# A change to a kernel

A Trainium2 kernel in raw Bass. Each change is traced through the code before it is run; then its result is given, and at the end why.

## The inputs

From the reference program:

~~~python
D_MODEL = 1024
BATCH = 1
SEQ = 512
DEPTH = 2
DEC_BATCH = 8
DEC_SEQ = 16
PAST_LEN = 128
CHUNK = 64
N_A = DEPTH // 2
N_B = DEPTH - N_A
GLA_HEADS = 4
GLA_DK = D_MODEL // 2 // GLA_HEADS
GLA_DV = D_MODEL // GLA_HEADS
GLA_RANK = 16
GLA_TAU = 16.0
GLA_BLOCK = 16
QK_W = GLA_HEADS * GLA_DK
V_W = GLA_HEADS * GLA_DV
GLA_IN = 2 * QK_W + 2 * V_W + GLA_RANK
ATT_HEADS = 16
ATT_KV_HEADS = 2
ATT_GROUP = ATT_HEADS // ATT_KV_HEADS
HEAD_DIM = D_MODEL // ATT_HEADS
KV_W = ATT_KV_HEADS * HEAD_DIM
WINDOW = 128
D_FF = 2816
CONV_W = 3
EPS = 1e-6
kernel_name = 'yoco_gla_swa_sink_convffn_stream_step'
_drawn_inputs = setup_inputs
def setup_inputs(seed: int = 0) -> dict:
    key = jax.random.key(seed)
    ks = jax.random.split(key, 32)
    f32 = jnp.float32
    def nrm(k, shape, scale=1.0):
        return jax.random.normal(k, shape, f32) * scale
    win_rows = min(WINDOW, PAST_LEN)
    return {
        'x_prompt': nrm(ks[0], (BATCH, SEQ, D_MODEL)),
        'x_sample': nrm(ks[1], (DEC_BATCH, DEC_SEQ, D_MODEL)),
        'state_gla': nrm(ks[2], (N_A, DEC_BATCH, GLA_HEADS, GLA_DK, GLA_DV)),
        'cache_k': nrm(ks[3], (DEC_BATCH, win_rows, ATT_KV_HEADS, HEAD_DIM)),
        'cache_v': nrm(ks[4], (DEC_BATCH, win_rows, ATT_KV_HEADS, HEAD_DIM)),
        'state_ffn_conv': nrm(ks[5], (DEPTH, DEC_BATCH, CONV_W - 1, 2 * D_FF)),
        'norm_mix': 1.0 + nrm(ks[6], (DEPTH, D_MODEL), 0.05),
        'norm_ffn': 1.0 + nrm(ks[7], (DEPTH, D_MODEL), 0.05),
        'norm_kv': 1.0 + nrm(ks[8], (D_MODEL,), 0.05),
        'norm_final': 1.0 + nrm(ks[9], (D_MODEL,), 0.05),
        'gla_w_in': nrm(ks[10], (N_A, D_MODEL, GLA_IN), D_MODEL ** -0.5),
        'gla_w_g2': nrm(ks[11], (N_A, GLA_RANK, QK_W), GLA_RANK ** -0.5),
        'gla_b_g2': nrm(ks[12], (N_A, QK_W), 0.1),
        'gla_g_onorm': 1.0 + nrm(ks[13], (N_A, GLA_DV), 0.05),
        'gla_w_out': nrm(ks[14], (N_A, V_W, D_MODEL), V_W ** -0.5),
        'w_kv': nrm(ks[15], (D_MODEL, 2 * KV_W), D_MODEL ** -0.5),
        'att_w_q': nrm(ks[16], (N_B, D_MODEL, ATT_HEADS * HEAD_DIM), D_MODEL ** -0.5),
        'att_sinks': nrm(ks[17], (N_B, ATT_HEADS), 1.0),
        'att_w_o': nrm(ks[18], (N_B, ATT_HEADS * HEAD_DIM, D_MODEL), (ATT_HEADS * HEAD_DIM) ** -0.5),
        'ffn_w_up': nrm(ks[19], (DEPTH, D_MODEL, 2 * D_FF), D_MODEL ** -0.5),
        'ffn_conv_w': nrm(ks[20], (DEPTH, CONV_W, 2 * D_FF), CONV_W ** -0.5),
        'ffn_conv_b': nrm(ks[21], (DEPTH, 2 * D_FF), 0.02),
        'ffn_w_down': nrm(ks[22], (DEPTH, D_FF, D_MODEL), D_FF ** -0.5),
    }
def setup_inputs(seed=0):
    import zlib
    import numpy as np
    out = dict(_drawn_inputs(seed))
    spreads = {}
    factors = {'att_sinks': 8.0, 'ffn_conv_b': 2.986}
    for name, (base, spread) in spreads.items():
        noise = np.random.default_rng([zlib.crc32(name.encode()), seed]).standard_normal(out[name].shape)
        drawn = base * np.exp(spread * noise) if base else spread * noise
        out[name] = __import__('jax').numpy.asarray(drawn.astype(out[name].dtype))
    for name, factor in factors.items():
        out[name] = (out[name] * factor).astype(out[name].dtype)
    return out
~~~

## The kernel

This version passes the check below. Parts that the changes do not touch are left out, as marked.

~~~python
from contextlib import ExitStack
import concourse.bass as bass
from concourse import mybir
ALU = mybir.AluOpType
ACT = mybir.ActivationFunctionType
AX = mybir.AxisListType
F32 = mybir.dt.float32
F32R = mybir.dt.float32r
BF16 = mybir.dt.bfloat16
D = 1024
SEQ = 512
NS, SL = 8, 16
T = SEQ + NS * SL
KT = D // 128
TT = T // 128
HALF = T // 2
# ... lines 17 to 24 left out
NH, HD, KVH, WIN, CH = 16, 64, 2, 128, 64
EPS = 1e-6
def build(nc, A, O):
    ctx = ExitStack()
    with ctx:
# ... lines 30 to 45 left out
        def sem(name):
            return ctx.enter_context(nc.semaphore(name))
        x_area, xs_area = area(4 * KT * T), area(8 * KT * T)
        X = at("x_res", [128, KT, T], F32, x_area)
        XH = at("x_hi", [128, KT, T], F32R, xs_area)
        XL = at("x_lo", [128, KT, T], F32R, xs_area + 4 * KT * T)
# ... lines 52 to 62 left out
        RB = sb("rstd_cols", [128, T])
# ... lines 64 to 73 left out
        AT = sb("scores", [128, 2, 128])
# ... lines 75 to 84 left out
        SKR = sb("sinks_rows", [128, KVH])
# ... lines 86 to 98 left out
        QI = at("q_inter", [128, 2, SEQ], F32, d_area)
        QM = at("q_by_seq", [128, NS // 2, 2, 2 * SL], F32, d_area + 4096)
        S0 = at("seq_states", [128, NS, DV], F32, d_area + 8192)
# ... lines 102 to 111 left out
        LEV0 = at("gla_levels0", [128, 3, SEQ], F32, e_area + 6 * KT * T)
        LEV1 = at("gla_levels1", [128, 2, SEQ], F32, e_area + 6 * KT * T + 12 * SEQ)
        LEV1C = at("gla_levels1_last", [128, SEQ], F32, ss_area)
# ... lines 115 to 137 left out
        KCR = at("cache_k_rows", [128, NS, KVH, 2, HD], F32, e_area)
        P = at("probs", [128, 2, 4 * 3 * CH], F32, e_area)
        KTD = at("keys_cols", [128, KVH, SEQ], F32, e_area + 8192)
        VP = at("v_prompt", [128, TT - 1, KVH, HD], F32, e_area + 12288)
        QS = at("seq_queries", [128, NS, KVH, 4 * SL], F32, e_area + 14336)
        PTA = at("probs_cols_window", [128, 2, 512], F32, e_area + 18432)
        PTB = at("probs_cols_own", [128, 2, 512], F32, e_area + 22528)
        KCT = at("seq_keys_cols", [128, KVH, NS, WIN + SL], F32, e_area + 26624)
        QF = at("q_cols", [128, KT // 2, T // CH, 2, CH], F32, e_area + 35840)
        KD = at("keys_twice", [128, TT, KVH, 2, HD], F32, d_area)
        V4 = at("v_new_rows", [128, KVH, HD], F32, d_area + 5120)
        VN = at("v_new", [SL, NS, KVH, HD], F32, d_area + 6144)
        VC = at("cache_v", [128, NS, KVH, HD], F32, DRAW_AREA)
        VS = at("v_shifted", [128, TT - 1, KVH, HD], F32, k_area)
# ... lines 152 to 154 left out
        PS = ctx.enter_context(nc.psum_tensor("ps", [128, 8, 512], F32))
# ... lines 156 to 162 left out
        full = sem("full")
        free = sem("free")
        x_free = sem("x_free")
        hi_done = sem("hi_done")
        lo_done = sem("lo_done")
# ... lines 168 to 239 left out
        a_chain = sem("a_chain")
        a_sum = sem("a_sum")
        a_nm = sem("a_nm")
        a_ex = sem("a_ex")
        a_p = sem("a_p")
# ... lines 245 to 250 stand in the diff
        T_GL, T_KQ, T_VR, T_WO = 0, 2, 10, 26
        T_F = [34, 96]
        T_KV, T_AQ, T_AO = 78, 80, 88
        w_in = A["gla_w_in"][0]
        pieces = [(w_in, 2 * H * DK + 2 * H * DV)]
# ... lines 256 to 259 left out
        later.update({T_AQ // 2 + n: (A["att_w_q"][0], 256 * n) for n in range(4)})
        later.update({T_AO // 2 + n: (A["att_w_o"][0], 256 * n) for n in range(4)})
        U_C, U_X, U_RS, U_GL, U_KQ, U_Z = 0, 1, 9, 10, 12, 20
        X_SLOTS, RS_SLOT, GL_SLOT = (2, 3, 0), 2, 1
        U_OT, U_WO = 24, 29
# ... lines 265 to 271 stand in the diff
        XLF = [KT, 4 * KT]
        NORM_F = [1, 3]
        RC = [0, 2, 3, 5, 6]
        STATS_READ = [0, U_GL + 2, U_F[0] + 3, U_Q + 1]
        GO = [TT - 1] + list(range(TT - 1))
        STEPS = H * TT
        GROUPS = 2 * STEPS
        SC_B, TR_B, O_B, ST_B, VR_B = 2, 3, 5, (4, 6, 7), (0, 1)
        def group_end(n):
            if n < 0:
# ... lines 282 to 288 stand in the diff
        def unit(u, n=HALF):
            return PS[:, 2 * (u % 4):2 * (u % 4) + 2, 0:n]
        def halves(ap):
            return ap.rearrange("p (a b) -> p a b", a=2)
        def f32(ap):
            return ap.bitcast(F32)
        def round_tile(act, n0, i=0, inc=1):
            p0 = n0 // 2
            act.wait_ge(s_raw[p0 % 2], 16 * (p0 // 2 + 1) + 16 * i)
            half = (n0 % 2) * 128
            act.activation(WH[:, n0 % 4, :, :], WRAW[:, p0 % 2, :, half:half + 128],
                           ACT.Copy).then_inc(hi_done, inc)
        def rest_tile(v, n0, i=0, inc=1):
            p0 = n0 // 2
            half = (n0 % 2) * 128
            v.wait_ge(hi_done, n0 + 1 + 4 * i)
            v.tensor_tensor(WL[:, n0 % 4, :, :], WRAW[:, p0 % 2, :, half:half + 128],
                            f32(WH[:, n0 % 4, :, :]), ALU.subtract).then_inc(lo_done, inc)
        def fm_tile(pe, n0, u0, i=0, wstep=4, ustep=4, fresh=None, release=False):
            pe.wait_ge(lo_done, n0 + 1 + wstep * i)
            if u0 >= 4:
                pe.wait_ge(free, u0 - 3 + ustep * i)
            for k in range(KT):
                if fresh is not None:
                    pe.wait_ge(xl_done, fresh + k + 1)
                for a, (w, x) in enumerate(((WH, XH), (WH, XL), (WL, XH))):
                    for f in range(2):
                        mm = pe.matmul(PS[:, 2 * (u0 % 4) + f, 0:HALF], w[:, n0 % 4, k, :],
                                       x[:, k, f * HALF:(f + 1) * HALF],
                                       start=(k == 0 and a == 0), stop=(k == KT - 1 and a == 2))
                if release and k < KT - 1:
                    mm.then_inc(x_free, 1)
            mm.then_inc(full, 1)
        def fm_half(pe, n0, u0, f):
            for k in range(KT):
                for a, (w, x) in enumerate(((WH, XH), (WH, XL), (WL, XH))):
                    mm = pe.matmul(PS[:, 2 * (u0 % 4) + f, 0:HALF], w[:, n0 % 4, k, :],
                                   x[:, k, f * HALF:(f + 1) * HALF],
                                   start=(k == 0 and a == 0), stop=(k == KT - 1 and a == 2))
            return mm
        def tm_unit(pe, n0, u0, groups, i=0, fresh=None):
            pe.wait_ge(lo_done, n0 + 2 + 4 * i)
            pe.wait_ge(free, u0 - 3 + 8 * i)
            for f, t in enumerate(groups):
                for k in range(KT):
                    if fresh is not None:
                        pe.wait_ge(xl_done, fresh + k + 1)
                    for a, (x, w) in enumerate(((XH, WH), (XH, WL), (XL, WH))):
# ... lines 337 to 340 left out
        def stat_cols(pe, u, norm):
            pe.wait_ge(ss_done, (KT + 1) * norm)
            pe.wait_ge(free, u - 3)
            for f in range(2):
                mm = pe.matmul(PS[:, 2 * (u % 4) + f, 0:HALF], ones[:, :], SS[:, f * HALF:(f + 1) * HALF],
# ... lines 346 to 353 left out
        def root_cols(act, u):
            act.wait_ge(full, u + 1)
            act.activation(halves(RB[:, :]), unit(u), ACT.Sqrt, bias=eps[:, 0:1], scale=1.0 / D).then_inc(rt_sq, 1)
# ... lines 357 to 364 left out
        def invert(v, count):
            v.wait_ge(rt_sq, count + 1)
            v.reciprocal(RB[:, :], RB[:, :]).then_inc(rstd, 1)
        def round_x(act, k, vec):
            act.activation(XH[:, k, :], X[:, k, :], ACT.Copy, scale=NW[:, vec + k:vec + k + 1]).then_inc(xh_done, 1)
        def rest_x(v, k, vec, base):
            v.wait_ge(xh_done, base + k + 1)
            v.scalar_tensor_tensor(out=XL[:, k, :], in0=X[:, k, :], scalar=NW[:, vec + k:vec + k + 1],
                                   in1=f32(XH[:, k, :]), op0=ALU.mult, op1=ALU.subtract).then_inc(xl_done, 1)
# ... lines 374 to 379 left out
        def add_and_resplit(v, n0, u0, vec, base):
            for j in range(KT - 1):
                add_x(v, j, u0 + j)
                rest_tile(v, n0 + 4 + j)
# ... lines 384 to 387 left out
            rest_tile(v, n0 + 4 + KT - 1)
        def square_and_resplit(act, n0, u0, norm, vec):
            for j in range(KT - 1):
                act.wait_ge(full, u0 + j + 1)
                round_tile(act, n0 + 4 + j)
                act.wait_ge(free, u0 + j + 1)
                square_x(act, j, norm)
            for k in range(KT - 1):
                act.wait_ge(x_free, (KT - 1) * (n0 // T_AO) + k + 1)
# ... lines 397 to 400 left out
            round_tile(act, n0 + 4 + KT - 1)
# ... lines 402 to 409 left out
        def add_x(v, m, u0, i=0, ustep=12, inc=1):
            v.wait_ge(full, u0 + 1 + ustep * i)
            v.tensor_tensor(halves(X[:, m, :]), halves(X[:, m, :]), unit(u0), ALU.add).then_inc(free, inc)
# ... lines 413 to 419 left out
        def ffn_pe(pe, L):
            t0, u0 = T_F[L], U_F[L]
            def up(js, us, base, i0, i, first):
                for j, u in zip(js, us):
                    fm_tile(pe, t0 + 4 * i0 + j, u0 + base + u, i, 4, 12, fresh=XLF[L] if first and j == 0 else None)
                    if first and j == 0:
                        stat_cols(pe, u0 + 2, NORM_F[L])
            def down(base, us, i0, i):
                for m, u in enumerate(us):
# ... lines 429 to 433 left out
                    for k in range(2):
                        for a, (wt, y) in enumerate(((DH, YH), (DH, YL), (DL, YH))):
                            for f in range(2):
                                mm = pe.matmul(PS[:, 2 * (w % 4) + f, 0:HALF], wt[:, k, 128 * m:128 * m + 128],
                                               y[:, k, f * HALF:(f + 1) * HALF],
                                               start=(k == 0 and a == 0), stop=(k == 1 and a == 2))
                    mm.then_inc(full, 1)
            def last_down(base):
                n = NIT * (L + 1)
                for ms, k in ((range(4), 0), (range(4), 1), (range(4, 8), None)):
                    for m in ms:
# ... lines 445 to 449 left out
                        for kk in ([k] if k is not None else [0, 1]):
                            for a, (wt, y) in enumerate(((DH, YH), (DH, YL), (DL, YH))):
                                for f in range(2):
                                    mm = pe.matmul(PS[:, 2 * (w % 4) + f, 0:HALF], wt[:, kk, 128 * m:128 * m + 128],
# ... lines 454 to 490 left out
        def ffn_dve(v, L, last, nextvec, nextx):
            t0, u0 = T_F[L], U_F[L]
            def evac(j, u, i, i0, first):
# ... lines 494 to 510 left out
                v.tensor_tensor(UB[:, j, SEQ + 2:CW].rearrange("p (s c) -> p s c", s=NS)[:, :, 2:2 + SL],
                                PS[:, b + 1, nb:HALF].rearrange("p (s c) -> p s c", s=NS),
                                RB[:, SEQ:T].rearrange("p (s c) -> p s c", s=NS), ALU.mult).then_inc(free, inc)
            def tile_col(j, i0, i):
                return (FT if j >= 2 else 0) + j % 2 + 2 * i0 + 2 * i
            def conv_taps(j, i0, i):
# ... lines 517 to 519 left out
                v.scalar_tensor_tensor(out=CB[:, j, :], in0=UB[:, j, 1:1 + CC], scalar=CWT[:, 1, bass.ds(c, 1)],
                                       in1=CB[:, j, :], op0=ALU.mult, op1=ALU.add).then_inc(conv, 1)
                v.wait_ge(conv, 2 * n + 1 + 8 * i)
                v.scalar_tensor_tensor(out=CB[:, j, :], in0=UB[:, j, 2:2 + CC], scalar=CWT[:, 2, bass.ds(c, 1)],
                                       in1=CB[:, j, :], op0=ALU.mult, op1=ALU.add).then_inc(conv, 1)
            def gate(j, i0, i):
# ... lines 526 to 531 left out
                v.tensor_tensor(Y[:, j, SEQ:T].rearrange("p (s c) -> p s c", s=NS), a, b, ALU.mult).then_inc(y_done, 1)
            def rest_y(j, i0, i):
                n = 2 * (NIT * L + i0) + j
                v.wait_ge(yh, n + 1 + 2 * i)
                v.tensor_tensor(YL[:, j, :], Y[:, j, :], f32(YH[:, j, :]), ALU.subtract).then_inc(yl, 1)
            def rest_down(c, i0, i):
                v.wait_ge(dhi, 4 * (NIT * L + i0) + c + 1 + 4 * i)
                v.tensor_tensor(DL[:, :, 256 * c:256 * c + 256], DRAW[:, :, 256 * c:256 * c + 256],
                                f32(DH[:, :, 256 * c:256 * c + 256]), ALU.subtract).then_inc(dlo, 1)
# ... lines 541 to 609 left out
        def ffn_act(act, L, last, nextvec, nextnorm):
# ... lines 611 to 619 left out
            def round_y(j, i0, i):
                act.wait_ge(y_done, 2 * (NIT * L + i0) + j + 1 + 2 * i)
                act.activation(YH[:, j, :], Y[:, j, :], ACT.Copy).then_inc(yh, 1)
            def round_down(c, i0, i):
                act.activation(DH[:, :, 256 * c:256 * c + 256], DRAW[:, :, 256 * c:256 * c + 256],
                               ACT.Copy).then_inc(dhi, 1)
            def step(i0, i, first=False, ahead=True):
# ... lines 627 to 630 left out
                def tile_ahead(j, w):
                    if ahead:
                        act.wait_ge(full, w + 1 + 12 * i)
                        round_tile(act, t0 + 4 * i0 + j + 4, i)
# ... lines 635 to 671 left out
        def ffn_pool(pool, L):
            u0 = U_F[L]
            def gather(jj, w, i0, i):
# ... lines 675 to 677 left out
                pool.tensor_tensor(to[:, :, 0:2], UB[:, a, SEQ:SEQ + 2],
                                   ones[:, 0:4].rearrange("p (a r) -> p a r", a=2), ALU.mult)
                pool.tensor_tensor(to[:, :, 2:18].rearrange("p a (s r) -> p a s r", s=NS),
                                   UB[:, a, SEQ + 2:CW].rearrange("p a (s c) -> p a s c", s=NS)[:, :, :, SL:SL + 2],
                                   ones[:, 0:4 * NS].rearrange("p (a s r) -> p a s r", a=2, s=NS), ALU.mult)\
# ... lines 683 to 707 left out
        def ffn_sp(sp, L):
            t0 = T_F[L]
            def step(i0, i):
                for q in range(2):
                    p0 = t0 // 2 + 2 * i0 + q
                    sp.wait_ge(lo_done, 2 * p0 - 2 + 4 * i)
# ... lines 714 to 724 left out
        def later_piece(sp, p):
            w, c = later[p]
            sp.wait_ge(lo_done, 2 * p - 2)
            sp.dma_start(WRAW[:, p % 2, :, :], w.rearrange("(k p) n -> p k n", p=128)[:, :, c:c + 256])\
                .then_inc(s_raw[p % 2], 16)
        def att_sp(sp):
            for p in (T_KV // 2, T_AQ // 2):
                later_piece(sp, p)
            tail_stores(sp, 0)
            later_piece(sp, T_AQ // 2 + 1)
            sp.wait_ge(free, U_KV)
            sp.wait_ge(s_tout, 128)
            for dup in range(2):
                for g in range(KVH):
                    sp.dma_start(KCR[:, :, g, dup, :], A["cache_k"][:, :, g, :].rearrange("s k d -> k s d")).then_inc(s_cache, 16)
            later_piece(sp, T_AQ // 2 + 2)
            sp.wait_ge(free, U_Q)
            sp.dma_start(VS[0:CH, :], VP[CH:128, :]).then_inc(s_vs, 16)
            sp.dma_start(VS[CH:128, 0:TT - 2], VP[0:CH, 1:TT - 1]).then_inc(s_vs, 16)
            sp.dma_start(VS[CH:128, TT - 2], VP[0:CH, 0]).then_inc(s_vs, 16)
            sp.dma_start(VC[:, :, :, :].rearrange("p s g d -> p s (g d)"),
                         A["cache_v"].rearrange("s k g d -> k s (g d)")).then_inc(s_vn, 16)
            for p in range(T_AQ // 2 + 3, T_AO // 2 + 1):
                later_piece(sp, p)
            for s in range(NS):
                sp.dma_start(VN[:, s], V4[SL * s:SL * s + SL]).then_inc(s_vn, 16)
            for p in range(T_AO // 2 + 1, T_AO // 2 + 2):
                later_piece(sp, p)
            for s in range(NS):
                r = slice(SL * s, SL * s + SL)
                sp.dma_start(O["k_s"][s, WIN - SL:WIN], KD[r, TT - 1, :, 0, :]).then_inc(s_out, 16)
                sp.dma_start(O["v_s"][s, WIN - SL:WIN], V4[r, :, :]).then_inc(s_out, 16)
            sp.dma_start(O["k_p"][0], KD[:, TT - 2, :, 0, :]).then_inc(s_out, 16)
            sp.dma_start(O["v_p"][0], VP[:, TT - 2, :, :]).then_inc(s_out, 16)
            for p in range(T_AO // 2 + 2, T_AO // 2 + 4):
                later_piece(sp, p)
            sp.wait_ge(a_o, NATT)
            sp.wait_ge(s_out, 16 * N_OUT)
# ... lines 763 to 769 stand in the diff
                                            ones[:, 0:CH].rearrange("p (s t) -> p s t", t=SL), ALU.mult)
                mm.then_inc(qz, 1)
        N_OUT = 2 + 2 * NS + 2
        def stat_bank(j):
            return 2 * ((U_KV + j) % 4) + 1
        def att_pe(pe):
# ... lines 776 to 783 left out
            for f in range(2):
                mm = pe.matmul(PS[:, stat_bank(1 + 2 * f), 0:HALF], ones[:, :], SS[:, f * HALF:(f + 1) * HALF],
                               start=True, stop=True)
            mm.then_inc(s_stat, 1)
            for j in range(2, 4):
# ... lines 789 to 795 stand in the diff
                for t in range(TT):
                    mm = pe.transpose(PS[:, 2 * (u % 4) + t // 4, 128 * (t % 4):128 * (t % 4) + 128],
                                      KD[:, t, g, :, :].rearrange("p a d -> p (a d)"), ident[:, :])
                mm.then_inc(full, 1)
            pe.wait_ge(s_cache, 16 * 4)
            for g in range(KVH):
                u = U_KC + g
                pe.wait_ge(free, u - 3)
                for s in range(NS):
                    mm = pe.transpose(PS[:, 2 * (u % 4) + s // 4, 128 * (s % 4):128 * (s % 4) + 128],
# ... lines 806 to 817 stand in the diff
                    for y in range(2):
                        for a in range(2):
                            h = slice(HD * a, HD * a + HD)
                            mm = pe.matmul(PS[:, score_bank(n) + a, nk * y:nk * y + nk],
                                           QF[h, 2 * g + y, c, :, :].rearrange("p m q -> p (m q)"),
                                           KTD[h, g, k0:k0 + nk], start=True, stop=True, tile_position=(HD * a, 0))
                else:
                    for x in range(2):
                        s_ = 2 * (n - NPR) + x
                        if s_ == 0:
                            pe.wait_ge(qz, KT)
                        for g in range(KVH):
                            for e in range(2):
                                h = slice(HD * e, HD * e + HD)
                                mm = pe.matmul(PS[h, score_bank(n) + x, (WIN + SL) * g:(WIN + SL) * (g + 1)],
                                               QS[h, s_, g, :], KCT[h, g, s_, :],
                                               start=True, stop=True, tile_position=(HD * e, HD * e))
                mm.then_inc(a_sc, 1)
            def transposes(n):
                pe.wait_ge(a_p, n + 1)
                if n == 0:
                    pe.wait_ge(free, U_AO)
# ... lines 840 to 843 left out
                if n >= NPR:
                    for j in range(4):
                        for x, k in enumerate((WIN, SL)):
                            mm = pe.transpose(PS[0:k, prob_bank(x), 128 * j:128 * j + 128],
                                              probs(n, WIN * x + (WIN + SL) * j, k), ident[:, :])
                else:
                    w = keys_of(n)
                    w0, w1 = key_parts(n)
                    for j in range(4 if w0 else 0):
                        mm = pe.transpose(PS[:, prob_bank(0), 128 * j:128 * j + 128],
                                          probs(n, w * j + (CH * (j % 2) if w1 else 0), 128), ident[:, :])
# ... lines 855 to 858 left out
            def values(n):
# ... lines 860 to 862 left out
                if n >= 2:
                    pe.wait_ge(a_ol, n - 1)
                b, o = n % 2, out_bank(n)
                if n == 0:
                    pe.wait_ge(s_vs, 16 * 3)
                if n >= NPR:
                    if n == NPR:
                        pe.wait_ge(s_vn, 16 * (NS + 1))
                    for j in range(4):
                        s_, g = 2 * (n - NPR) + j // 2, j % 2
                        for e in range(2):
                            c = slice(128 * j + HD * e, 128 * j + HD * e + HD)
                            pe.matmul(PS[HD * e:HD * e + HD, o, HD * j:HD * j + HD], VC[:, s_, g, :], PTA[:, b, c],
                                      start=True, stop=False, tile_position=(0, HD * e))
                        for e in range(2):
                            c = slice(128 * j + HD * e, 128 * j + HD * e + HD)
                            mm = pe.matmul(PS[HD * e:HD * e + HD, o, HD * j:HD * j + HD], VN[:, s_, g, :],
                                           PTB[0:SL, b, c], start=False, stop=True, tile_position=(0, HD * e))
                else:
                    c, g = ATT_STEPS[n]
                    w0, w1 = key_parts(n)
                    if w0:
                        for a in range(2):
                            vv, t = v_rows(c - 2 + a if w1 else 0, 0)
                            mm = pe.matmul(PS[HD * a:HD * a + HD, o, 0:256], vv[:, t, g, :],
                                           PTA[:, b, :].rearrange("p (y a q) -> p y a q", y=2, a=2)[:, :, a, :],
                                           start=True, stop=not w1, tile_position=(0, HD * a))
                    if w1:
                        for a in range(2):
                            h = slice(HD * a, HD * a + HD)
                            vv, t = v_rows(c - 2 * a if w0 else c, a)
# ... lines 894 to 910 stand in the diff
                if n >= 3:
                    values(n - 3)
            pe.wait_ge(lo_done, T_AO + 2)
            pe.wait_ge(a_ex, NATT)
            fm_half(pe, T_AO + 1, U_AO + 1, 0)
            pe.wait_ge(a_ol, NATT)
            for j in range(2):
                fm_half(pe, T_AO + j, U_AO + j, 1).then_inc(full, 1)
# ... lines 919 to 931 stand in the diff
            if n >= NPR:
                return True, True
            c = ATT_STEPS[n][0]
            return c > 0, c != 1
        def both(n):
            return sum(all(key_parts(m)) for m in range(n + 1))
        def keys_of(n):
            return window(ATT_STEPS[n][0])[1] if n < NPR else WIN + SL
# ... lines 940 to 945 left out
        def heads_out(n):
            i_ = PS[:, out_bank(n), 0:256]
            if n < NPR:
                c, g = ATT_STEPS[n]
                return [i_.rearrange("p (m q) -> p m q", m=4)] + \
                    [x[:, 4 * g:4 * g + 4, CH * c:CH * c + CH] for x in (XH, XL)]
            c = SEQ + 2 * SL * (n - NPR)
            return [i_.rearrange("p (s k t) -> p s k t", s=2, t=SL)] + \
                [x[:, :, c:c + 2 * SL].rearrange("p k (s t) -> p s k t", t=SL) for x in (XH, XL)]
        def att_dve(v):
# ... lines 956 to 958 left out
            for j, groups in enumerate(TMU):
# ... lines 960 to 966 left out
                for f, t in enumerate(groups):
                    k = PS[:, 2 * (u % 4) + f, 0:KVH * HD].rearrange("p (g d) -> p g d", g=KVH)
                    vv = PS[:, 2 * (u % 4) + f, KVH * HD:256].rearrange("p (g d) -> p g d", g=KVH)
                    for dup in range(2):
                        v.tensor_scalar(KD[:, t, :, dup, :], k, RT[:, t:t + 1], None, ALU.mult)
                    o = V4[:, :, :] if t == TT - 1 else VP[:, t, :, :]
                    mm = v.tensor_scalar(o, vv, RT[:, t:t + 1], None, ALU.mult)
                mm.then_inc(free, 1)
            for n in (T_AQ + 2, T_AQ + 3):
                rest_tile(v, n)
# ... lines 977 to 979 left out
            for half in range(2):
                rows = slice(CH * half, CH * half + CH)
                v.tensor_copy(SKP[rows, :].rearrange("p (m e) -> p m e", e=2),
                              SKB[rows, :].rearrange("p (m f e) -> p m f e", f=2, e=2)[:, :, half, :])
            v.tensor_tensor(SKT[:, :], SKB[:, :], HB[:, :], ALU.mult).then_inc(sink_v, 1)
            v.wait_ge(sink_v, 1)
            v.tensor_reduce(SKR[:, :], SKT[:, :].rearrange("p (g h) -> p g h", g=KVH), AX.X, ALU.add).then_inc(sink_v, 1)
            def maxima(n):
                v.wait_ge(a_sc, n + 1)
                b = n % 2
                w = keys_of(n)
                sc = PS[:, score_bank(n):score_bank(n) + 2, 0:2 * w].rearrange("p a (y k) -> p a y k", y=2)
                if n < NPR:
                    g = ATT_STEPS[n][1]
                    m = NM[:, b, :].rearrange("p (y a) -> p a y", a=2)
                    o, sink, se = NM[:, b, :], SKP[:, 4 * g:4 * g + 4], SE[:, b, :]
                else:
                    m = NM[:, b, :].rearrange("p (s g) -> p s g", s=2)
                    o, sink = m, SKR[:, :].rearrange("p (s g) -> p s g", s=1).to_broadcast([128, 2, KVH])
                    se = SE[:, b, :].rearrange("p (s g) -> p s g", s=2)
                v.tensor_reduce(m, sc, AX.X, ALU.max).then_inc(a_chain, 1)
                v.wait_ge(a_chain, 2 * n + 1)
                v.tensor_tensor(o, o, sink, ALU.max).then_inc(a_chain, 1)
                v.wait_ge(a_chain, 2 * n + 2)
                v.tensor_tensor(se, sink, o, ALU.subtract)
                v.tensor_scalar(NM[:, b, :], NM[:, b, :], -1.0, None, ALU.mult).then_inc(a_nm, 1)
            def normalise(n):
                b = n % 2
                v.wait_ge(a_ex, n + 1)
# ... lines 1009 to 1013 left out
                for j in range(4):
                    mm = v.tensor_scalar(probs(n, w * j, w), probs(n, w * j, w), ES[:, b, j:j + 1], None, ALU.mult)
                mm.then_inc(a_p, 1)
            def own_to_sbuf(n):
                if not all(key_parts(n)):
                    return
                v.wait_ge(a_tr, n + 1)
                if n >= 2:
                    v.wait_ge(a_o, n - 1)
# ... lines 1023 to 1068 stand in the diff
            act.wait_ge(s_stat, 1)
            act.activation(RT[:, :], PS[:, stat_bank(0), 0:TT], ACT.Sqrt, bias=eps[:, 0:1], scale=1.0 / D).then_inc(rt_sq, 1)
            act.wait_ge(s_stat, 2)
            for f in range(2):
                mm = act.activation(RB[:, f * HALF:(f + 1) * HALF], PS[:, stat_bank(1 + 2 * f), 0:HALF], ACT.Sqrt,
                                    bias=eps[:, 0:1], scale=1.0 / D)
            mm.then_inc(rt_sq, 1)
            act.wait_ge(full, U_KV + 4)
            for k in range(KT):
# ... lines 1078 to 1085 stand in the diff
                b = n % 2
                act.wait_ge(a_nm, n + 1)
                if n >= 2:
                    act.wait_ge(a_tr, n - 1)
                w = keys_of(n)
# ... lines 1091 to 1094 left out
                act.activation(SE[:, b, :], SE[:, b, :], ACT.Exp).then_inc(a_ex, 1)
            def to_sbuf(n):
                act.wait_ge(a_tr, n + 1)
                if n >= 2:
                    act.wait_ge(a_o, n - 1)
                b = n % 2
                if key_parts(n)[0]:
                    act.activation(PTA[:, b, :], PS[:, prob_bank(0), :], ACT.Copy).then_inc(a_pt, 1)
                else:
                    act.activation(PTB[:, b, 0:256], PS[:, prob_bank(1), 0:256], ACT.Copy).then_inc(a_pt, 1)
            def round_out(n):
                act.wait_ge(a_o, n + 1)
                i_, oh, _ = heads_out(n)
# ... lines 1108 to 1121 stand in the diff
                u = U_Y + t
                pe.wait_ge(free, u - 3)
                for k in range(KT):
                    if t == 0:
                        pe.wait_ge(free, U_Y - 2 - KT + k + 1)
# ... lines 1127 to 1141 left out
        def final_dve(v):
            v.wait_ge(s_nfb, 16)
            for t in range(TT):
# ... lines 1145 to 1148 left out
                v.scalar_tensor_tensor(out=YO[:, t, :], in0=rows_unit(u), scalar=RT[:, t:t + 1], in1=NFB[:, :],
                                       op0=ALU.mult, op1=ALU.mult).then_inc(free, 1)
# ... lines 1151 to 1172 left out
        def front_sp(sp):
# ... lines 1174 to 1188 left out
            def piece(p):
                w, c = pieces[p]
                sp.wait_ge(lo_done, 2 * p - 2)
# ... lines 1192 to 1204 left out
            for p in range(2, p_vr + 4):
                piece(p)
                if p == 2:
                    sp.dma_start(SKB[:, :], A["att_sinks"].to_broadcast([128, NH])).then_inc(s_sink, 16)
                    for o, c in (("k_s", "cache_k"), ("v_s", "cache_v")):
                        sp.dma_start(O[o][:, 0:WIN - SL], A[c][:, SL:WIN]).then_inc(s_out, 16)
# ... lines 1211 to 1230 left out
        def front_pool(pool):
# ... lines 1232 to 1246 left out
            bands = [[0, KVH], [-SL, 4], [-HD, 2]]
# ... lines 1248 to 1250 left out
            pool.affine_select(out=HB[:, :], in_=HB[:, :], compare_op=ALU.is_ge, fill=0.0, base=SL - 1,
                               pattern=[[0, KVH], [SL, 4], [HD, 2]], channel_multiplier=-1).then_inc(azero, 1)
# ... lines 1253 to 1294 left out
        def front_pe(pe):
# ... lines 1296 to 1317 left out
            pe.wait_ge(lo_done, T_GL + 2)
# ... lines 1319 to 1361 left out
            pe.wait_ge(lo_done, T_WO + 1)
# ... lines 1363 to 1365 left out
            fm_half(pe, T_WO, U_WO, 1).then_inc(full, 1)
# ... lines 1367 to 1370 left out
        def front_dve(v):
# ... lines 1372 to 1375 left out
            for k in range(KT):
                x = x_columns(k)
                v.wait_ge(xh_done, k + 1)
                v.scalar_tensor_tensor(out=XL[:, k, :], in0=x, scalar=NW[:, V_MIX + k:V_MIX + k + 1],
                                       in1=f32(XH[:, k, :]), op0=ALU.mult, op1=ALU.subtract).then_inc(xl_done, 1)
                v.tensor_copy(X[:, k, :], x).then_inc(free, 1)
                if k == 0:
                    v.wait_ge(hi_done, T_GL + 2)
                    v.tensor_tensor(WL[:, T_GL % 4, :, 0:RANK], WRAW[:, 0, :, 0:RANK], f32(WH[:, T_GL % 4, :, 0:RANK]),
                                    ALU.subtract).then_inc(lo_done, 2)
                if k == 3:
                    v.tensor_reduce(EO[:, 0:1], EV[:, :], AX.X, ALU.add).then_inc(dve, 1)
                    v.wait_ge(dve, 1)
                    v.tensor_scalar(EO[:, 1:2], EO[:, 0:1], -1.0, 1.0, ALU.mult, ALU.add).then_inc(dve, 1)
# ... lines 1390 to 1403 left out
            v.tensor_tensor(halves(GLS[0:RANK, :]), PS[0:RANK, 2 * GL_SLOT:2 * GL_SLOT + 2, 0:HALF],
                            halves(RB[0:RANK, :]), ALU.mult).then_inc(free, 3)
# ... lines 1406 to 1418 left out
            v.memset(M128[:, 0:SEQ:128], 0.0).then_inc(dve, 1)
            v.memset(M128[:, SEQ:T:SL], 0.0).then_inc(dve, 1)
# ... lines 1421 to 1429 left out
            v.tensor_tensor(LA[:, :, :], LA[:, :, :], AB[:, :, :], ALU.subtract).then_inc(s_la, 1)
# ... lines 1431 to 1452 left out
            for n, (g, p) in enumerate(OT_PARTS):
                v.wait_ge(oth, n + 1)
                for e in range(2):
                    i_, oh, ol = ot_views(g, p, e)
# ... lines 1457 to 1486 left out
        def front_act(act):
# ... lines 1488 to 1500 left out
            for k in range(KT):
# ... lines 1502 to 1504 left out
                if k == 0:
                    act.wait_ge(s_raw[0], 16)
                    act.activation(WH[:, T_GL % 4, :, 0:RANK], WRAW[:, 0, :, 0:RANK], ACT.Copy).then_inc(hi_done, 2)
# ... lines 1508 to 1517 left out
            act.activation(halves(RB[:, :]), PS[:, 2 * RS_SLOT:2 * RS_SLOT + 2, 0:HALF], ACT.Copy).then_inc(rt_sq, 1)
# ... lines 1519 to 1541 left out
            for n, (g, p) in enumerate(OT_PARTS):
# ... lines 1543 to 1546 left out
                for e in range(2):
                    i_, oh, _ = ot_views(g, p, e)
# ... lines 1549 to 1560 left out
        def vr_group(pe, m):
            n0 = T_VR + 2 * (m // TT)
            t = GO[m % TT]
            pe.wait_ge(lo_done, n0 + 2)
# ... lines 1565 to 1573 left out
        def vr_evict(e, m):
# ... lines 1575 to 1577 left out
            if is_v:
                e.tensor_scalar(V[:, t, DV * (h % 2):DV * (h % 2) + DV], i_, r, None, ALU.mult).then_inc(v_free, 1)
            elif h == 0:
                e.tensor_scalar(RS[:, t, 0:DV], i_, r, None, ALU.mult).then_inc(r_free, 1)
            else:
                e.activation(RS[:, t, DV * h:DV * h + DV], i_, ACT.Copy, scale=r).then_inc(r_free, 1)
# ... lines 1584 to 1588 left out
        def gla_pe(pe):
            pe.wait_ge(s_mask, NMASK)
            def scores(n):
                h, g = n // TT, GO[n % TT]
                s = h % 2
                if n % TT == 0:
                    pe.wait_ge(prep, 2 * h + 1)
                    pe.wait_ge(prepp, h + 1)
                if n % TT == 1:
                    pe.wait_ge(prepl, h + 1)
                    pe.wait_ge(preplp, h + 1)
                if n:
                    pe.wait_ge(kt_done, n)
                pe.transpose(PS[:, TR_B, 0:128], kr(s)[:, 128 * g:128 * g + 128], ident[:, :]).then_inc(tr_full, 1)
                if n:
                    pe.wait_ge(att, n)
                c = slice(128 * g, 128 * g + 128)
                mm = pe.matmul(PS[:, SC_B, 0:128], kd(s)[:, c], qd(s)[:, c], start=True, stop=True)
                if g < TT - 1:
                    for l in range(1, 4):
                        x = lev(s, l)[:, c]
                        mm = pe.matmul(PS[:, SC_B, 128 * l:128 * l + 128], x, x, start=True, stop=True)
                mm.then_inc(sc_full, 1)
# ... lines 1612 to 1657 left out
        def gla_sums(v, h):
# ... lines 1659 to 1662 left out
            v.tensor_tensor_scan(B16[:, :], M16[:, :], LA[:, h, :], 0.0, ALU.mult, ALU.add).then_inc(cum, 1)
            v.tensor_tensor_scan(B128[:, :], M128[:, :], LA[:, h, :], 0.0, ALU.mult, ALU.add).then_inc(cum, 1)
# ... lines 1665 to 1675 left out
        def gla_operands(v, h):
# ... lines 1677 to 1679 left out
            v.tensor_tensor(qd(s), qd(s), QK[:, H + h, :], ALU.mult).then_inc(prep, 1)
        def gla_queries(v, h):
# ... lines 1682 to 1688 left out
            v.tensor_copy(QM[:, :, 1, SL:2 * SL], qs[:, 1:NS:2, :]).then_inc(prep, 1)
# ... lines 1690 to 1695 left out
        def pool_kr(pool, h):
# ... lines 1697 to 1704 left out
            pool.tensor_tensor(kr(s)[:, SEQ:T].rearrange("p (s t) -> p s t", t=SL),
                               bs[:, :, SL - 1:SL].to_broadcast([128, NS, SL]), bs, ALU.subtract).then_inc(argk, 1)
        def pool_operands(pool, h):
# ... lines 1708 to 1710 left out
            pool.tensor_tensor(QI[:, s, :], QI[:, s, :], QK[:, H + h, 0:SEQ], ALU.mult).then_inc(prepp, 1)
# ... lines 1712 to 1756 left out
        def gla_dve(v):
            def mask(n):
# ... lines 1759 to 1762 left out
                if g == TT - 1:
                    v.tensor_tensor(AT[:, n % 2, :], PS[:, SC_B, 0:128], MASK[:, 0, :], ALU.mult).then_inc(att, 1)
# ... lines 1765 to 1772 left out
            def after(n):
# ... lines 1774 to 1779 left out
                v.tensor_tensor(r, PS[:, O_B, 0:DV], r, ALU.mult).then_inc(og, 1)
                for x in range(4 if j == 0 else 1):
# ... lines 1782 to 1795 left out
                    else:
                        v.wait_ge(st_done, cnt)
                        v.scalar_tensor_tensor(out=ST[:, :], in0=ST[:, :], scalar=DEC[:, h % 2, j - 1:j],
                                               in1=PS[:, b, 0:DV], op0=ALU.mult, op1=ALU.add).then_inc(st_done, 1)
# ... lines 1800 to 1823 left out
        def gla_act(act):
            def keys(n):
# ... lines 1826 to 1832 left out
                else:
                    act.activation(KTK[:, 2 * (n % 2), :], PS[:, TR_B, 0:128], ACT.Copy).then_inc(kt_done, 1)
# ... lines 1835 to 1933 left out
~~~

## The check

Each version is built for the chip and then run in the instruction-level simulator with its race detector on. The run must end, and the outputs must be finite and agree with the reference within bounds. A version can fail by a data race, a semaphore race, a deadlock, NaN or inf, wrong values, a read of memory that it has not written, or a refusal by the build. The simulator fills memory that was never written with NaN and refuses most reads of bytes that still belong to an earlier tile.

## Change 1, to the kernel above

~~~diff
--- before.py
+++ after.py
@@ -245,6 +245,10 @@
         a_tr = sem("a_tr")
         a_pt = sem("a_pt")
         a_ptb = sem("a_ptb")
+        q_full = sem("q_full")
+        q_free = sem("q_free")
+        a_back = sem("a_back")
+        a_hb = sem("a_hb")
         a_o = sem("a_o")
         a_oh = sem("a_oh")
         a_ol = sem("a_ol")
@@ -265,7 +269,7 @@
         FFN_UNITS = 6 + 12 * (NIT - 1) + 2 + KT
         U_KV = U_WO + KT + FFN_UNITS
         U_Q, U_KT, U_KC = U_KV + 4, U_KV + 8, U_KV + 10
-        U_AO = U_KC + 6
+        U_AO = U_KC + 2
         U_F = [U_WO + KT, U_AO + KT]
         U_Y = U_F[1] + FFN_UNITS
         XF = [KT, 4 * KT]
@@ -282,7 +286,8 @@
                 return 2 * TT
             return min(2 * TT + (26 * (n + 1) + 7) // 15, GROUPS) if n < STEPS - TT else min(22 + n, GROUPS)
         TMU = [[0], [1], [2, 3], [4]]
-        ATT_STEPS = [(0, 0), (1, 0), (0, 1), (1, 1)] + [(c, g) for c in range(2, SEQ // CH) for g in range(KVH)]
+        ATT_STEPS = [(c, g) for g in range(KVH) for c in range(SEQ // CH)]
+        NCH = SEQ // CH
         NPR = len(ATT_STEPS)
         NATT = NPR + NS // 2
         V_MIX, V_FFN, V_KV, V_FIN, V_ON, V_BG = 0, 16, 32, 40, 48, 50
@@ -763,7 +768,10 @@
             conv_loads(sp, 1)
         def att_pool(pool):
             for j in range(KT):
-                pool.wait_ge(free, u_q(j) + 1)
+                if j < 4:
+                    pool.wait_ge(free, U_Q + j + 1)
+                else:
+                    pool.wait_ge(q_free, 2 * (j - 4) + 2)
                 for c in range(2):
                     mm = pool.tensor_tensor(QS[:, 4 * c:4 * c + 4, j // 4, SL * (j % 4):SL * (j % 4) + SL],
                                             QF[:, j // 2, SEQ // CH + c, j % 2, :].rearrange("p (s t) -> p s t", t=SL),
@@ -789,7 +797,7 @@
                 tm_unit(pe, T_KV, U_KV + j, TMU[j])
             fm_tile(pe, T_AQ, U_Q, fresh=3 * KT)
             for j in range(1, 4):
-                fm_tile(pe, T_AQ + j, u_q(j))
+                fm_tile(pe, T_AQ + j, U_Q + j)
             for g in range(KVH):
                 u = U_KT + g
                 pe.wait_ge(free, u - 3)
@@ -806,12 +814,14 @@
                                       KCR[:, s, g, :, :].rearrange("p a d -> p (a d)"), ident[:, :])
                 mm.then_inc(full, 1)
             def scores(n):
-                if n >= 2:
+                if n == 0:
+                    pe.wait_ge(free, U_KC + 2)
+                elif n <= NCH:
+                    pe.wait_ge(a_ex, n)
+                else:
                     pe.wait_ge(a_ex, n - 1)
-                if n < 2:
-                    pe.wait_ge(free, u_q(4 + n) + 1)
-                if n == 2:
-                    pe.wait_ge(free, u_q(7) + 1)
+                if n == NCH:
+                    pe.wait_ge(q_free, 8)
                 if n < NPR:
                     c, g = ATT_STEPS[n]
                     k0, nk = window(c)
@@ -894,17 +904,23 @@
                             mm = pe.matmul(PS[h, o, 0:256], vv[h, t, g, :], PTB[h, b, 0:256],
                                            start=not w0, stop=True, tile_position=(HD * a, HD * a))
                 mm.then_inc(a_o, 1)
-            for j in range(4, 8):
-                fm_tile(pe, T_AQ + j, u_q(j))
-                if j == 6:
-                    scores(0)
-            for n in range(1, NATT + 3):
+            def query_half(n):
+                j, f = 4 + n // 2, n % 2
+                if f == 0:
+                    pe.wait_ge(lo_done, T_AQ + j + 1)
+                if n >= 2:
+                    pe.wait_ge(q_free, n - 1)
+                fm_half(pe, T_AQ + j, U_AO + 1, f).then_inc(q_full, 1)
+            for n in range(NATT + 3):
                 if n < NATT:
                     scores(n)
+                if n < NCH:
+                    query_half(n)
                 if n == NATT + 1:
                     pe.wait_ge(lo_done, T_AO + 1)
                     pe.wait_ge(a_ex, NATT - 1)
-                    pe.wait_ge(a_ol, 2 * HALF // CH)
+                    pe.wait_ge(a_back, 4)
+                    pe.wait_ge(a_ol, NCH + HALF // CH)
                     fm_half(pe, T_AO, U_AO, 0)
                 if 2 <= n < NATT + 2:
                     transposes(n - 2)
@@ -919,13 +935,12 @@
             for j in range(2, KT):
                 fm_tile(pe, T_AO + j, U_AO + j, release=j == KT - 1)
         def score_bank(n):
-            return 2 * ((U_AO + n % 2) % 4)
+            return 2 * ((U_AO + (n % 2 if n > NCH else 0)) % 4)
+        ROUND_AO = [2, 4, 6, 8]
         def prob_bank(part):
             return 2 * ((U_AO + 2) % 4) + part
         def out_bank(n):
             return 2 * ((U_AO + 3) % 4) + n % 2
-        def u_q(j):
-            return U_Q + j + (4 if j >= 4 else 0)
         def window(c):
             return CH * max(c - 2, 0), CH * min(c + 1, 3)
         def key_parts(n):
@@ -1023,46 +1038,62 @@
                 r, w = (128, 256) if n < NPR else (SL, 512)
                 v.tensor_copy(PTB[0:r, n % 2, 0:w], PS[0:r, prob_bank(1), 0:w]).then_inc(a_ptb, 1)
             def rest_out(n):
-                v.wait_ge(a_oh, n + 1)
+                if n < NCH:
+                    v.wait_ge(a_o, n + 1)
+                    v.tensor_copy(QF[:, 0:2, n, :, :].rearrange("p k m q -> p k (m q)"),
+                                  PS[:, out_bank(n), 0:256].rearrange("p (k q) -> p k q", k=2)).then_inc(a_ol, 1)
+                    return
+                v.wait_ge(a_oh, n - NCH + 1)
                 i_, oh, ol = heads_out(n)
                 v.tensor_tensor(ol, i_, f32(oh), ALU.subtract).then_inc(a_ol, 1)
+            def rest_first(k):
+                v.wait_ge(a_hb, k + 1)
+                oh, ol = [x[:, k, 0:SEQ].rearrange("p (c q) -> p c q", q=CH) for x in (XH, XL)]
+                v.tensor_tensor(ol, QF[:, k // 2, 0:NCH, k % 2, :], f32(oh), ALU.subtract).then_inc(a_back, 1)
+            def query_out(n):
+                j, f = 4 + n // 2, n % 2
+                v.wait_ge(q_full, n + 1)
+                v.scalar_tensor_tensor(out=QF[:, j // 2, 5 * f:5 * f + 5, j % 2, :],
+                                       in0=PS[:, 2 * ((U_AO + 1) % 4) + f, 0:HALF].rearrange("p (c q) -> p c q", q=CH),
+                                       scalar=HD ** -0.5, in1=RB[:, HALF * f:HALF * f + HALF].rearrange("p (c q) -> p c q", q=CH),
+                                       op0=ALU.mult, op1=ALU.mult).then_inc(q_free, 1)
             v.reciprocal(RB[:, :], RB[:, :]).then_inc(rstd, 1)
             v.wait_ge(rstd, RC[2] + 2)
-            for j in range(KT):
-                if j == 4:
-                    for g in range(KVH):
-                        u = U_KT + g
-                        v.wait_ge(full, u + 1)
-                        v.tensor_copy(KTD[:, g, :], PS[:, 2 * (u % 4), :])
-                        v.tensor_copy(KCT[:, g, :, WIN:WIN + SL], PS[:, 2 * (u % 4) + 1, 0:NS * SL]
-                                      .rearrange("p (s t) -> p s t", s=NS)).then_inc(free, 1)
-                    for g in range(KVH):
-                        u = U_KC + g
-                        v.wait_ge(full, u + 1)
-                        v.tensor_copy(KCT[:, g, :, 0:WIN].rearrange("p (b s) k -> p b s k", b=2),
-                                      PS[:, 2 * (u % 4):2 * (u % 4) + 2, :].rearrange("p b (s k) -> p b s k", k=WIN))\
-                            .then_inc(free, 1)
-                if j == KT - 1:
-                    maxima(0)
-                v.wait_ge(full, u_q(j) + 1)
+            for j in range(4):
+                v.wait_ge(full, U_Q + j + 1)
                 v.scalar_tensor_tensor(out=QF[:, j // 2, :, j % 2, :].rearrange("p (a c) q -> p a c q", a=2),
-                                       in0=unit(u_q(j)).rearrange("p a (c q) -> p a c q", q=CH),
+                                       in0=unit(U_Q + j).rearrange("p a (c q) -> p a c q", q=CH),
                                        scalar=HD ** -0.5, in1=RB[:, :].rearrange("p (a c q) -> p a c q", a=2, q=CH),
                                        op0=ALU.mult, op1=ALU.mult).then_inc(free, 1)
-                if j < KT - 1:
-                    rest_tile(v, T_AQ + 4 + j)
+                rest_tile(v, T_AQ + 4 + j)
+            for g in range(KVH):
+                u = U_KT + g
+                v.wait_ge(full, u + 1)
+                v.tensor_copy(KTD[:, g, :], PS[:, 2 * (u % 4), :])
+                v.tensor_copy(KCT[:, g, :, WIN:WIN + SL], PS[:, 2 * (u % 4) + 1, 0:NS * SL]
+                              .rearrange("p (s t) -> p s t", s=NS)).then_inc(free, 1)
+            for g in range(KVH):
+                u = U_KC + g
+                v.wait_ge(full, u + 1)
+                v.tensor_copy(KCT[:, g, :, 0:WIN].rearrange("p (b s) k -> p b s k", b=2),
+                              PS[:, 2 * (u % 4):2 * (u % 4) + 2, :].rearrange("p b (s k) -> p b s k", k=WIN))\
+                    .then_inc(free, 1)
             v.wait_ge(free, U_AO)
-            for n in range(1, NATT + 4):
+            for n in range(NATT + 4):
                 if n < NATT:
                     maxima(n)
-                if n == 3:
-                    rest_tile(v, T_AQ + 4 + KT - 1)
                 if 2 <= n < NATT + 2:
                     own_to_sbuf(n - 2)
-                if n <= NATT:
+                if 1 <= n <= NATT:
                     normalise(n - 1)
+                if 1 <= n <= NCH:
+                    query_out(n - 1)
+                if n in ROUND_AO:
+                    rest_tile(v, T_AO + ROUND_AO.index(n))
                 if n >= 4:
                     rest_out(n - 4)
+                if 0 <= n - NCH - 4 < 4:
+                    rest_first(n - NCH - 4)
             add_and_resplit(v, T_AO, U_AO, V_FFN + KT, XF[1])
         def att_act(act):
             load_table(act, ACT.Sqrt)
@@ -1078,8 +1109,8 @@
                 round_x(act, k, V_MIX + KT)
             for n in (T_AQ + 2, T_AQ + 3):
                 round_tile(act, n)
-            for j in range(KT - 1):
-                act.wait_ge(full, u_q(j) + 1)
+            for j in range(4):
+                act.wait_ge(full, U_Q + j + 1)
                 round_tile(act, T_AQ + 4 + j)
             load_table(act, ACT.Exp)
             def exponentials(n):
@@ -1108,14 +1139,22 @@
                 act.activation(oh, i_, ACT.Copy).then_inc(a_oh, 1)
             act.wait_ge(full, U_KC + 2)
             for n in range(NATT + 4):
-                if n >= 4:
+                if n >= NCH + 4:
                     round_out(n - 4)
                 if 2 <= n < NATT + 2:
                     to_sbuf(n - 2)
                 if n < NATT:
                     exponentials(n)
-                if n == 2:
-                    round_tile(act, T_AQ + 4 + KT - 1)
+                if n in ROUND_AO:
+                    x = ROUND_AO.index(n)
+                    act.wait_ge(q_full, 2 * x + 2)
+                    round_tile(act, T_AO + x)
+                if 0 <= n - NCH - 4 < 4:
+                    k = n - NCH - 4
+                    if k == 0:
+                        act.wait_ge(a_ol, NCH)
+                    act.activation(XH[:, k, 0:SEQ].rearrange("p (c q) -> p c q", q=CH), QF[:, k // 2, 0:NCH, k % 2, :],
+                                   ACT.Copy).then_inc(a_hb, 1)
             square_and_resplit(act, T_AO, U_AO, 3, V_FFN + KT)
         def final_pe(pe):
             for t in range(TT):
~~~

### Trace

Step 1. Hunks in order.
- Semaphores `q_full`, `q_free`, `a_back`, `a_hb` are added.
- `U_AO` moves from `U_KC + 6` to `U_KC + 2`, which also moves `U_F[1]` and `U_Y`.
- `ATT_STEPS` becomes g-major and `NCH` is named.
- `att_pool` waits on `free` for j < 4 and on `q_free` for j = 4..7, then reads QF and writes QS.
- `att_pe` issues only query tiles 0..3 up front.
- `scores` has new waits (`free`, `a_ex`, and `q_free` at n == NCH).
- `query_half` runs tiles 4..7 by halves inside the attention loop.
- `score_bank` is single-buffered for n <= NCH; `ROUND_AO` appears and `u_q` goes.
- `rest_out` parks the first eight outputs in QF; `rest_first` and `query_out` are new; the DVE loop is rebuilt.
- The ACT loop rounds AO tiles at n = 2, 4, 6, 8, delays `round_out`, and rounds the parked outputs at n = 12..15.

Step 2. Unit numbers. The fixed terms of FFN_UNITS are printed; NIT is not, but 2816/256 gives 11, so FFN_UNITS = 136. Then U_KV = 173, U_Q = 177, U_KT = 181, U_KC = 183, U_AO = 185. Four query units no longer increment `full` or `free`, so lowering `U_AO` by 4 keeps both counts in step. 185 % 4 = 1, as 189 % 4 was, so the banks are unchanged: scores 2,3 (and 4,5), probabilities 6,7, outputs 0,1.

Step 3. Does the g-major order need queries not yet written? Steps 0..7 are (c, 0) and read `QF[h, 2 * g + y, c, ...]` with g = 0, so planes 0 and 1, written from j = 0..3. `pe.wait_ge(free, U_KC + 2)` at n == 0 requires 185 releases, which covers those plus KTD and KCT. Steps 8..15 read planes 2 and 3, written by `query_out`; the cover is `if n == NCH: pe.wait_ge(q_free, 8)`. For data this is sufficient: eight calls, one increment each.

Step 4. Banks of the query halves. `fm_half(pe, T_AQ + j, U_AO + 1, f)` writes bank 2*(186 % 4)+f = 4+f. The previous user was unit 182 (U_KT + 1), released before `scores(0)` passes. For n >= 2, `q_free >= n - 1` means `query_out(n-2)` has read that same bank. Scores 0..8 stay in banks 2,3; each waits `a_ex >= n`, so the previous exponentials are finished. Score 9 takes banks 4,5 after `q_free >= 8`; score 10 waits `a_ex >= 9`, which covers score 8. No collision is found.

Step 5. Weight slots. Tiles 84..87 occupy slots 0..3 after `full >= U_Q + j + 1`. AO tile 88 + x goes to slot x after `q_full >= 2x + 2`, when both halves that read tile 84 + x are complete. `rest_tile` at the same n waits for `hi_done`. The sequence 82..91 is unbroken, so `hi_done` and `lo_done` keep their counts. Pieces 44 and 45 need `lo_done` 86 and 88, both reached before the attention loop.

Step 6. Run the three queues for the first trips.
- n = 0: PE issues scores(0), query_half(0) (q_full 1). DVE runs maxima(0); ACT runs exponentials(0), a_ex 1.
- n = 1: PE issues scores(1) after a_ex 1, then query_half(1). DVE runs maxima(1), normalise(0), query_out(0): q_free 1.
- n = 2: PE issues scores(2), then query_half(2) after q_free 1, then transposes(0). DVE runs maxima(2), normalise(1), query_out(1): q_free 2, then rest_tile(88), which waits for ACT's round_tile after exponentials(2); a_nm 3 already stands.
These trips progress.

Step 7. Middle trip, n = 4. PE: scores(4) at a_ex 4, query_half(4) at q_free 3, from query_out(2) on DVE's trip 3. DVE: maxima(4), own_to_sbuf(2) at a_tr 3 and a_o 1, normalise(3), query_out(3), rest_tile(89), rest_out(0) at a_o 1. Each producer sits at an earlier place. `rest_out(0)` overwrites `QF[:, 0:2, 0]`, whose only reader, scores(0), finished long before; Pool reads chunks 8 and 9 only.

Step 8. Trip 7. PE: scores(7) at a_ex 7; query_half(7) at q_free 6, met by query_out(5) on DVE's trip 6; q_full 8. DVE: maxima(7), then query_out(6): q_free 7. So after DVE's trip 7 `q_free` is exactly 7 and `a_sc` is 8.

Step 9. Trip 8, the boundary. Does the eighth `q_free` come before it is needed? PE's scores(8) executes `elif n <= NCH: pe.wait_ge(a_ex, n)`, met once exponentials(7) ends, and then `if n == NCH: pe.wait_ge(q_free, 8)`. The eighth increment is query_out(7), reached by `if 1 <= n <= NCH: query_out(n - 1)` at n = 8. On the same DVE trip the first statement is `if n < NATT: maxima(n)`, hence maxima(8), whose first line is `v.wait_ge(a_sc, n + 1)`, i.e. 9. The ninth `a_sc` increment is the last instruction of scores(8), behind the PE wait.

Step 10. Is there any way out of that ring? `a_sc` is incremented only in `scores` among the printed lines, and `q_free` only in `query_out`. DVE cannot reach query_out(7) past its own wait, since each engine takes its stream in program order; the Trainium skill's overview gives every engine its own instruction stream, synchronised only through semaphores. PE likewise cannot skip its wait. ACT stops too: at n = 8, exponentials(8) waits for a_nm 9, which maxima(8) would give. Pool stops at j = 7, waiting for `q_free` 8. SP waits at the end on `a_o`. The ring is PE `q_free >= 8` → DVE `a_sc >= 9` → PE, and it does not depend on timing.

Step 11. Remaining places. In `rest_out` the PSUM 256 columns split as k = 2 by 128, matching planes 0:2 by (m q); `rest_first(k)` reads plane k//2, half k%2, so head-tile k is restored correctly. `a_oh` counts from step 8, matching `round_out` starting at n - 4 = 8. `a_ol` still rises once per step in order. `query_out` has one PSUM input and one SBUF input, legal for the Vector engine, whose PSUM page forbids two PSUM tensor inputs. Lines 840-843 and 860-862 are left out, but the trips above do not depend on them for the ring.

Step 12. Weighing. Banks, weight slots, counts and parked data close. The one fault is the circular wait at n = 8, certain on every schedule, and no race or unwritten read was found ahead of it. The forecast is that the run stops in the attention phase with PE, DVE, ACT and Pool all waiting: a deadlock.

Verdict before the run: it deadlocks (chance of passing: 3 in 100).

### Result

The version deadlocked.

~~~text
DeadlockException: Deadlock detected!
simulate(): machine quiescent with 27 timeline(s) still parked — deadlock:
  Core 0: DVE waits for PE, PE waits for DVE.
  The program has branches, so an instruction said to be still to come may never run.
  Core 0: DVE is stuck at I-3288 (TensorReduc
~~~

## Trying a fix

Steps 9 and 10 found this ring. The message's DVE stuck at I-3288, a TensorReduce, fits the reduction in `maxima(8)` waiting for `a_sc` 9, and its PE waiting for DVE fits `q_free` 8. The message is cut there. `query_out(7)` must precede `maxima(8)`.

~~~diff
--- before.py
+++ after.py
@@ -1081,4 +1081,6 @@
             v.wait_ge(free, U_AO)
             for n in range(NATT + 4):
+                if 1 <= n <= NCH:
+                    query_out(n - 1)
                 if n < NATT:
                     maxima(n)
@@ -1087,6 +1089,4 @@
                 if 1 <= n <= NATT:
                     normalise(n - 1)
-                if 1 <= n <= NCH:
-                    query_out(n - 1)
                 if n in ROUND_AO:
                     rest_tile(v, T_AO + ROUND_AO.index(n))
~~~

`query_out(n - 1)` needs only `q_full` n, from PE's trip n - 1, so it can stand before `maxima(n)`. At n = 8 it gives `q_free` 8, which lets `scores(8)` give `a_sc` 9. Counts and buffers stay unchanged. Later trips, the parked outputs and the handover to the AO tiles have not run yet; the printed waits close there, but left-out waits on `a_pt` or `a_ptb` leave some risk. Chance of passing: 84 in 100.

The patched version passed the check.

The pass bears out the cause: with `query_out(n - 1)` ahead of `maxima(n)`, the attention loop and what follows it run to the end. The forecast's doubt rested on left-out lines and named no fault. The patch cures the ring and keeps the whole change, though it was not run on a chip. The ring needs the new place only at n = 8; on trips 1 to 7 the maxima now also stand behind a query evacuation. They wait for no later PE work, since `scores(n)` follows `query_half(n - 1)`. The printed code shows no other place to mend.

## Why change 1 failed

The rule, from the code: a wait must not need an increment that stands, in another engine's program order, behind a wait, direct or through further engines, on something that the first engine makes only after its own wait.

Before the change the last query evacuation stood ahead of `maxima(1)`, and the final query wait was in `scores(2)`, so no ring formed. The ring would hang a chip too, since the Trainium skill's overview page gives each engine its own instruction stream, synchronised only through semaphores.

The trace in hindsight. The forecast was right. Step 9 decided it, and step 10 closed the ring. Step 10 has two false parts. The first is "ACT stops too: at n = 8, exponentials(8) waits for a_nm 9". On trip 8 ACT reaches `to_sbuf(6)` first, whose `act.wait_ge(a_tr, n + 1)` needs 7. PE's `transposes(6)` follows `scores(8)` on trip 8, and only six transposes ran by trip 7, so ACT likely stops at `to_sbuf(6)`; the `a_tr` increment itself stands in left-out lines. The second is that SP waits at the end on `a_o`. Before that wait SP comes to `later_piece(sp, p)` with p = 47, whose `sp.wait_ge(lo_done, 2 * p - 2)` needs 92. `rest_tile` for tile 91 stands behind `maxima(8)` on DVE's trip 8, so `lo_done` stays at 91 and SP stops at that piece. The ring is unaffected. The pass of the patched version shows that the bank, slot and parked-output doubts closed in steps 4, 5 and 11 raise no fault in the simulator.

To carry over. When work on two engines is interleaved in one software-pipelined loop, check the trip where one stage's last result becomes another's input: on the engine that makes that result, the producing step must stand before any wait on what the consumer then makes.
